# A change to a kernel

A Trainium2 kernel in raw Bass. Each change is traced through the code before it is run; then its result is given, and at the end why.

## The inputs

From the reference program:

~~~python
D_MODEL = 1024
BATCH = 1
SEQ = 1024
DEPTH = 2
GRID_W = 64
EPS = 1e-6
A_HEADS = 8
A_HEAD_DIM = D_MODEL // 16
A_WIDTH = A_HEADS * A_HEAD_DIM
CONV_WIDTH = 3
B_GROUPS = 4
B_GROUP_DIM = D_MODEL // 8
B_WIDTH = B_GROUPS * B_GROUP_DIM
EVEN_IN = 4 * A_WIDTH + 2 * B_WIDTH
EVEN_MIX = A_WIDTH + B_WIDTH
HEAD_DIM = 128
N_HEADS = D_MODEL // HEAD_DIM
N_KV_HEADS = N_HEADS // 4
Q_WIDTH = N_HEADS * HEAD_DIM
KV_WIDTH = N_KV_HEADS * HEAD_DIM
ODD_IN = 2 * Q_WIDTH + 2 * KV_WIDTH
ROPE_THETA = 10000.0
Q_BLOCK = 128
N_EVEN = (DEPTH + 1) // 2
N_ODD = DEPTH // 2
DEPTH_2 = 1
D_MIX = 2 * D_MODEL
D_POOL = D_MIX // 2
D_MLSTM = D_MIX - D_POOL
POOL_WINDOWS = (2, 4, 8, 16)
N_POOL_GROUPS = len(POOL_WINDOWS)
POOL_GROUP_DIM = D_POOL // N_POOL_GROUPS
N_HEADS_2 = 4
HEAD_DIM_2 = D_MLSTM // N_HEADS_2
QKV_BLOCK = 4
N_QKV_BLOCKS = D_MLSTM // QKV_BLOCK
CONV_WIDTH_2 = 5
CHUNK = 128
N_DIRS = 2
NEG_INF = -1e30
_drawn_inputs = setup_inputs
def setup_inputs(seed=0):
    out = dict(first_inputs(seed))
    for name, value in second_inputs(seed + 1).items():
        if name != "x":
            out[name + "_2"] = value
    return out
def setup_inputs(seed=0):
    import zlib
    import numpy as np
    out = dict(_drawn_inputs(seed))
    spreads = {}
    factors = {'norm_odd': 8.0, 'q_gain': 8.0, 'k_gain': 8.0, 'conv_b_2': 4.996}
    for name, (base, spread) in spreads.items():
        noise = np.random.default_rng([zlib.crc32(name.encode()), seed]).standard_normal(out[name].shape)
        drawn = base * np.exp(spread * noise) if base else spread * noise
        out[name] = __import__('jax').numpy.asarray(drawn.astype(out[name].dtype))
    for name, factor in factors.items():
        out[name] = (out[name] * factor).astype(out[name].dtype)
    return out
~~~

## The kernel

This version passes the check below. Parts that the changes do not touch are left out, as marked.

~~~python
from contextlib import ExitStack
import numpy as np
import concourse.bass as bass
from concourse import mybir
P = 128
S = 1024
D = 1024
KT = D // P
HALF = 512
EPS = 1e-6
F32 = mybir.dt.float32
F32R = mybir.dt.float32r
# ... lines 13 to 20 left out
SCORE_SCALE = float(P) ** -0.5
WINDOWS = (2, 4, 8, 16)
PAD = 8
MH = 4
MD = 256
VE = MD + 1
CH = S // P
NDIR = 2
# ... lines 29 to 31 left out
BASE = np.cumsum([0, EVEN_IN, EVEN_OUT, ODD_IN, ODD_OUT, SEC_IN, SEC_OUT]).tolist()
# ... lines 33 to 41 left out
def linker(eng, step):
    count = {}
    def link(instruction, semaphore=None):
        semaphore = step if semaphore is None else semaphore
        instruction.then_inc(semaphore, 1)
        count[id(semaphore)] = count.get(id(semaphore), 0) + 1
        eng.wait_ge(semaphore, count[id(semaphore)])
    def signal(semaphore):
        eng.sem_inc(semaphore, 1)
        count[id(semaphore)] = count.get(id(semaphore), 0) + 1
    return link, signal
def build(nc, x_t, weight_units, channel_params, ident_in, dft_d, dft_s, rope, edge, masks, block_mask,
          qkv_blocks, gate_w, gate_b, pool_w, reset_mask, out):
    ctx = ExitStack()
    with ctx:
        def sem(name):
            return ctx.enter_context(nc.semaphore(name))
# ... lines 59 to 71 left out
        def keep(name, shape, dt=F32):
            tensor = nc.alloc_sbuf_tensor_at(name, shape, dt, offset=at[0])
            size = 4
            for n in shape[1:]:
                size *= n
            at[0] += -(-size // 32) * 32
            assert at[0] <= nc.sbuf_usable_end, name
            return tensor
        par = keep("par", [P, N_PARAMS])
        ident = keep("ident", [P, P])
        ones = keep("ones", [P, P])
        eps_col = keep("eps_col", [P, 1])
# ... lines 84 to 90 left out
        def col(name, i=0):
            return par[:, PARAMS[name] + i:PARAMS[name] + i + 1]
# ... lines 93 to 159 left out
        u_rows = keep("u_rows", [P, KT, S + 4])
        c_rows = keep("c_rows", [P, KT, S])
# ... lines 162 to 164 left out
        sz_p = keep("sz_p", [P, S])
        y_d_start = at[0]
        y_d = keep("y_d", [P, 2, S])
# ... lines 168 to 178 stand in the diff
        assert at[0] <= phase_start
        h_tok = [nc.alloc_sbuf_tensor_at(f"h_tok{h}", [P, CH, MD], F32, offset=phase_start + 8 * h * S)
                 for h in range(MH)]
        at[0] = phase_start + 4 * KT * (2 * S + 4)
        bd = keep("bd", [P, 3, KT, P])
        blocks_e = keep("blocks_e", [P, 3, KT, 4])
        bmask_e = keep("bmask_e", [P, 32])
# ... lines 186 to 195 stand in the diff
        assert at[0] <= y_d_start
        at[0] = y_d_start + 4 * 2 * S
# ... lines 198 to 208 left out
        v_tok = keep("v_tok", [P, 2, CH, VE])
        k_w = keep("k_w", [P, NDIR, MD])
        out_e = keep("out_e", [P, 2, S])
        bm_b = keep("bm_b", [P, NDIR, S])
# ... lines 213 to 220 left out
        pair = [ctx.enter_context(nc.psum_tensor(f"pair{i}", [P, S], F32)) for i in range(2)]
        aux = ctx.enter_context(nc.psum_tensor("aux", [P, 4 * HALF], F32))
# ... lines 223 to 231 left out
        pair_free = [sem(f"pair_free{i}") for i in range(2)]
# ... lines 233 to 242 left out
        y_stored = [sem(f"y_stored{i}") for i in range(2)]
# ... lines 244 to 265 left out
        consts_e, rows_in = sem("consts_e"), sem("rows_in")
        rows_clear, bm_made, row_act, row_dve = sem("rows_clear"), sem("bm_made"), sem("row_act"), sem("row_dve")
        g_made, g_moved, decay_in = sem("g_made"), sem("g_moved"), sem("decay_in")
        gt_done, gt_ready, bd_ready = sem("gt_done"), sem("gt_ready"), sem("bd_ready")
        bm_loaded, bm_ready = sem("bm_loaded"), sem("bm_ready")
        prep_done, prep_act, ones_made = sem("prep_done"), sem("prep_act"), sem("ones_made")
        st_done, e_ready, wt_made, ab_done = sem("st_done"), sem("e_ready"), sem("wt_made"), sem("ab_done")
        kw_ready, upd_done, state_ready, acp_ready, h_done = (
# ... lines 274 to 279 stand in the diff
            return unit if unit < BASE[5] else BASE[5] + (unit - BASE[5]) // 2
        def last_unit(job):
# ... lines 282 to 284 left out
        OP0 = {"even": 0, "y1": KT, "odd": 2 * KT, "y2": 3 * KT, "in": 4 * KT, "y3": 5 * KT}
        UNIT0 = {"even": BASE[0], "y1": BASE[1], "odd": BASE[2], "y2": BASE[3], "in": BASE[4], "y3": BASE[5]}
# ... lines 287 to 290 left out
        def stored(layer, n):
            return 16 * (STORED[layer][n % 2] + n // 2 + 1)
        def back(layer, k):
            before = {"y1": 0, "y2": int(k < THROUGH["y1"]),
                      "y3": int(k % KT < THROUGH["y1"]) + int(k % KT < THROUGH["y2"])}[layer]
            return 16 * (before + k // KT + 1)
        def side_bank(h, n):
            if h >= 1:
# ... lines 299 to 305 stand in the diff
        def _(sp):
            loaded = [0]
            def weights_to(n):
                for u in range(loaded[0], min(n, UNITS)):
                    if u >= 3:
                        sp.wait_ge(w_split, u - 2)
                    if u == 0:
                        sp.dma_start(w_raw[:, 0, 0:HALF], weight_units[0][:, 0:HALF]).then_inc(w_first, 16)
                        sp.dma_start(xa[:, 0, :], x_t[0]).then_inc(x_loaded[0], 16)
                        sp.dma_start(w_raw[:, 0, HALF:S], weight_units[0][:, HALF:S]).then_inc(w_loaded[0], 16)
# ... lines 316 to 318 left out
            def store_y(layer, n, buf):
                if n < THROUGH[layer]:
                    sp.wait_ge(y_made, Y0[layer] + n + 1)
                    sp.dma_start(Y_DRAM[layer][n], buf[:, n % 2, :]).then_inc(y_stored[n % 2], 16)
            def load_y(layer, k, buf, slots):
                sp.wait_ge(y_stored[k % 2], stored(layer, k))
# ... lines 325 to 334 left out
            sp.dma_start(ident[:, :], ident_in).then_inc(consts, 16)
            sp.dma_start(tab_d[:, :, :], dft_d).then_inc(tables_in, 16)
            sp.dma_start(tab_s[:, :, :, :], dft_s).then_inc(tables_in, 16)
            for j in range(AB):
# ... lines 339 to 341 left out
                if j == 2:
                    sp.wait_ge(rstd_ready, 1)
                    for k in range(THROUGH["y1"]):
                        sp.wait_ge(y_stored[k % 2], stored("y1", k))
# ... lines 346 to 364 left out
            sp.dma_start(blocks_d[:, :, :, :], qkv_blocks[1]).then_inc(consts_d, 16)
# ... lines 366 to 386 left out
            def load_bm(h):
                if h >= 1:
                    sp.wait_ge(wt_made, NDIR * h)
# ... lines 390 to 392 left out
            sp.wait_ge(y_made, Y0["y3"] + KT)
            sp.wait_ge(gate_stored, 16)
            sp.wait_ge(rows_clear, 2)
            for d in range(NDIR):
                sp.dma_start(i_row[32 * d:32 * d + MH, :],
                             gate_dram[MH * d:MH * d + MH, :]).then_inc(rows_in, 16)
# ... lines 399 to 405 stand in the diff
                weights_to(min(BASE[4] + 28 + t, BASE[5] + 3))
                sp.wait_ge(mz_ready, t + 1)
# ... lines 408 to 421 left out
                if t == KT - 3:
                    sp.wait_ge(g_moved, 16 * 12)
# ... lines 424 to 430 stand in the diff
                for t in range(2):
                    if h >= 1:
                        sp.wait_ge(y_made, Y0["y3"] + KT + 2 * h + t - 1)
# ... lines 434 to 437 left out
            load_mz(0)
            for h in range(MH):
# ... lines 440 to 446 stand in the diff
                if h >= 1:
                    for t in range(2):
                        store_y("y3", KT + 2 * (h - 1) + t, out_e)
                    load_mz(h)
            for k in range(4, 6):
                load_y("y3", k, xf, KT)
# ... lines 453 to 457 left out
            for k in range(KT):
                sp.wait_ge(op_ready, OP0["y3"] + max(q for q in range(THROUGH["y3"]) if q % KT == k) + 1)
                sp.dma_start(xf[:, k, :], x2_dram[k]).then_inc(x_loaded[k], 16)
            sp.wait_ge(op_ready, OP0["y3"] + 2 * KT)
# ... lines 462 to 470 left out
        def _(pool):
            def split(u):
                if u == 0:
                    pool.wait_ge(w_first, 16)
                    pool.tensor_copy(w_hi[:, 0, 0:HALF], w_raw[:, 0, 0:HALF]).then_inc(w_half, 1)
                    pool.wait_ge(w_half, 1)
                    pool.tensor_tensor(w_lo[:, 0, 0:HALF], w_raw[:, 0, 0:HALF], w_hi[:, 0, 0:HALF],
                                       ALU.subtract).then_inc(w_half, 1)
                    pool.wait_ge(w_loaded[0], 16)
                    pool.tensor_copy(w_hi[:, 0, HALF:S], w_raw[:, 0, HALF:S]).then_inc(w_hi_done, 1)
                    pool.wait_ge(w_hi_done, 1)
                    pool.tensor_tensor(w_lo[:, 0, HALF:S], w_raw[:, 0, HALF:S], w_hi[:, 0, HALF:S],
                                       ALU.subtract).then_inc(w_split, 1)
# ... lines 484 to 490 left out
                pool.tensor_tensor(w_lo[:, u % 2, :], w_raw[:, u % 3, :], w_hi[:, u % 2, :],
                                   ALU.subtract).then_inc(w_split, 1)
            def mask(h):
                pool.wait_ge(bm_loaded, 32 * (h + 1))
                for d in range(NDIR):
                    rows = bm_b[:, d, :].rearrange("p (c s) -> p c s", c=CH)
                    pool.tensor_tensor(rows, rows, mask_sb[:, d, :].unsqueeze(1).broadcast_to([P, CH, P]),
                                       ALU.add).then_inc(bm_ready, 1)
            def norm_low(op0):
                for k in range(1, KT, 2):
                    pool.wait_ge(hi_ready, op0 + k + 1)
                    pool.tensor_tensor(op_lo[:, k, :], stage_n[:, k % 4, :], op_hi[:, k, :],
                                       ALU.subtract).then_inc(low_made, 1)
            for u in range(BASE[5]):
# ... lines 505 to 511 stand in the diff
            for h in range(1, MH):
                mask(h)
# ... lines 514 to 516 left out
        def _(pe):
            def unit(u, job, hi, lo, layer, kt0=0, wait_operand=False, first=True, last=True):
                pe.wait_ge(w_split, u + 1)
                if first and job >= 2:
                    pe.wait_ge(pair_free[job % 2], job // 2)
# ... lines 522 to 691 left out
            pe.wait_ge(pair_free[0], (BASE[2] + 4) // 2)
            pe.wait_ge(pair_free[1], (BASE[2] + 4) // 2)
# ... lines 694 to 762 left out
            for g in range(4):
                for i in range(4):
# ... lines 765 to 767 left out
                    if i >= 2:
# ... lines 769 to 771 left out
                        if 2 * g + m >= 1:
                            pe.wait_ge(y_made, Y0["y3"] + 2 * g + m)
                        for half in range(2):
                            cols = slice(half * HALF, (half + 1) * HALF)
                            for k in range(2):
                                mm = pe.matmul(aux[:, cols], pw_sb[:, g % 2, k, m * P:(m + 1) * P],
                                               pooled[:, k, cols], start=(k == 0), stop=(k == 1))
# ... lines 779 to 826 stand in the diff
                for c in range(CH):
# ... lines 828 to 836 stand in the diff
                    c = n if d == 0 else CH - 1 - n
                    g = NDIR * CH * h + m
                    ks = NDIR * (CH - 1) * h + m
# ... lines 840 to 853 stand in the diff
                        pe.wait_ge(kw_ready, ks + 1)
                        if ks >= 1:
                            pe.wait_ge(state_ready, ks)
                        for i in range(2):
                            o = aux[:, 2 * HALF + i * HALF:2 * HALF + i * HALF + VE]
# ... lines 859 to 878 stand in the diff
            mm.then_inc(ht_done, 2)
            pe.wait_ge(acp_ready, NDIR * CH * MH)
            pe.wait_ge(h_done, NDIR * CH * MH)
            for e in range(KT):
                for i in range(2):
                    unit(BASE[5] + 2 * e + i, BASE[5] + e, o_hi, o_lo, "y3", kt0=KT * i,
                         wait_operand=(e == 0), first=(i == 0), last=(i == 1))
            final_stats(acc_f, sq_f[:, (KT - 1) % 2, :], aux[:, 0:S])
        @block.scalar
        def _(act):
            link, signal = linker(act, act_step)
# ... lines 890 to 1002 left out
            def exponentials(t):
# ... lines 1004 to 1006 left out
                link(act.activation(prob[:, t % 2, :], aux[:, (t % 2) * S:(t % 2 + 1) * S], ACT.Exp,
                                     bias=stat_b[:, t % 2, 0:1], scale=SCORE_SCALE,
# ... lines 1009 to 1073 left out
            for g in range(4):
                for i in range(2):
# ... lines 1076 to 1082 left out
                    if n == 2:
                        act.wait_ge(gate_done, 1)
                        act.wait_ge(consts_d, 80)
                        link(act.activation(gate_rows[:, :], aux[0:16, 2 * HALF:4 * HALF], ACT.Identity,
                                             bias=gb_sb[:, :]), gate_ready)
                for i in range(2):
# ... lines 1089 to 1091 left out
                    if n >= 1:
                        act.wait_ge(y_made, Y0["y3"] + n)
# ... lines 1094 to 1103 left out
            def gate_factors():
                d0, d1 = slice(0, MH), slice(32, 32 + MH)
                act.wait_ge(row_dve, 1)
                link(act.activation(b_row[d0, :], t_row[d0, :], ACT.Exp, scale=-1.0))
                link(act.activation(b_row[d1, :], reversed_row(t_row[d1, :]), ACT.Exp, scale=-1.0))
                link(act.activation(dec_row[d0, :], dec_tmp[d0, :], ACT.Exp))
                link(act.activation(dec_row[d1, :], reversed_row(dec_tmp[d1, :]), ACT.Exp))
                act.wait_ge(row_dve, 2)
                link(act.activation(t_row[d0, :], f_row[d0, :], ACT.Exp))
                link(act.activation(t_row[d1, :], reversed_row(f_row[d1, :]), ACT.Exp))
# ... lines 1114 to 1119 stand in the diff
                if t < 2:
                    act.wait_ge(y_stored[t], stored("y3", KT - 2 + t))
                else:
                    act.wait_ge(mz_stored[t % 2], 16 * (t // 2))
                link(act.activation(y_d[:, t % 2, :], pair[u % 2][:, :], ACT.Silu), mz_ready)
                signal(pair_free[u % 2])
                if t == 0:
# ... lines 1127 to 1188 stand in the diff
                y_hi("y3", k, xf[:, k % KT, :] if k < THROUGH["y3"] else out_e[:, k % 2, :], o_hi)
            norm_squares(3, xf, sq_f, acc_f, 2 * KT)
            norm_ahead()
            norm_rstd(5, aux[:, 0:S], rstd_f)
        @block.vector
        def _(dve):
            link, signal = linker(dve, dve_step)
# ... lines 1196 to 1250 left out
            for j in range(AB):
# ... lines 1252 to 1290 left out
                if j >= 1:
                    dve.wait_ge(y_stored[0], stored("y1", 2 * j - 2))
# ... lines 1293 to 1302 left out
                if j >= 1:
                    dve.wait_ge(y_stored[1], stored("y1", 2 * j - 1))
# ... lines 1305 to 1400 left out
            def gate_values(n):
                h, m = n // 4, n % 4
                dve.wait_ge(pv_done, n + 1)
                if m == 0:
                    dve.wait_ge(szq_ready, h + 1)
                    if h >= 2:
                        dve.wait_ge(y_stored[h % 2], stored("y2", h - 2))
# ... lines 1408 to 1489 left out
            for g, w in enumerate(WINDOWS):
                left = (w - 1) // 2
                right = w - 1 - left
                for i in range(2):
                    n = 2 * g + i
                    dve.wait_ge(px_ready, n + 1)
                    src, length, span, b = pool_pad[:, :], S + 2 * PAD, 1, 0
                    while span < w:
                        length -= span
                        dst = conv_acc[:, b, 0:length]
                        link(dve.tensor_tensor(dst, src[:, 0:length], src[:, span:span + length], ALU.add))
                        src, b, span = conv_acc[:, b, :], 1 - b, 2 * span
# ... lines 1502 to 1511 left out
                for i in range(2):
# ... lines 1513 to 1515 left out
                    if n >= 2:
                        dve.wait_ge(y_stored[n % 2], stored("y3", n - 2))
# ... lines 1518 to 1544 left out
            signal(bm_made)
            signal(row_dve)
            def by_chunk(row):
                return row[:, :].rearrange("p (c s) -> p c s", c=CH)
            link(dve.tensor_tensor(by_chunk(f_row), by_chunk(f_row),
                                 mp_row[:, :].unsqueeze(2).broadcast_to([36, CH, P]), ALU.add))
            signal(row_dve)
# ... lines 1552 to 1564 stand in the diff
                link(dve.memset(v_tok[:, b, :, MD:VE], 1.0))
            signal(ones_made)
            dve.wait_ge(decay_in, 16)
            def weigh_scores(h, d):
# ... lines 1569 to 1586 stand in the diff
                c = n if d == 0 else CH - 1 - n
                r = MH * d + h
                if n < CH - 1:
                    dve.wait_ge(upd_done, ks + 1)
                    upd = aux[:, 2 * HALF:4 * HALF].rearrange("p (i e) -> p i e", i=2)[:, :, 0:VE]
                    if n == 0:
                        link(dve.tensor_copy(state[:, d, :, :], upd), state_ready)
                    else:
                        link(dve.scalar_tensor_tensor(out=state[:, d, :, :], in0=state[:, d, :, :],
# ... lines 1596 to 1638 stand in the diff
                dve.wait_ge(mz_in[i], 16 * (h + 1))
# ... lines 1640 to 1675 stand in the diff
            for i in range(2):
                out_gain(MH - 1, i, aux[:, i * S:(i + 1) * S])
            for k in range(3, 6):
                y_low(k)
            for i in range(2):
                out_gate(MH - 1, i)
# ... lines 1682 to 1696 left out
def _tables():
# ... lines 1698 to 1700 left out
    scale = 1.0 / np.sqrt(S * P)
# ... lines 1702 to 1732 left out
        cols, k0 = b if isinstance(b, tuple) else (b, 0)
# ... lines 1734 to 1764 left out
    params = {"norm_even": by_block(a["norm_even"][0]), "conv_w": taps(a["conv_w"][0]),
              "norm_odd": by_block(a["norm_odd"][0]), "final_norm": by_block(a["final_norm"]),
              "norm_in": by_block(a["norm_in_g_2"][0]), "norm_out": by_block(a["norm_out_g_2"]),
              "q_gain": np.stack([a["q_gain"][0][pair_order], a["q_gain"][0][np.roll(pair_order, P // 2)]], 1),
              "k_gain": np.stack([a["k_gain"][0][pair_order], a["k_gain"][0][np.roll(pair_order, P // 2)]], 1),
              "pool_scale": by_block(a["pool_scale_2"][0]), "conv_w2": taps(a["conv_w_2"][0]),
# ... lines 1771 to 1790 left out
~~~

## The check

Each version is built for the chip and then run in the instruction-level simulator with its race detector on. The run must end, and the outputs must be finite and agree with the reference within bounds. A version can fail by a data race, a semaphore race, a deadlock, NaN or inf, wrong values, a read of memory that it has not written, or a refusal by the build. The simulator fills memory that was never written with NaN and refuses most reads of bytes that still belong to an earlier tile.

## Change 1, to the kernel above

~~~diff
--- before.py
+++ after.py
@@ -168,11 +168,10 @@
         pw_sb = keep("pw_sb", [P, 2, 2, MD])
         gate_rows = keep("gate_rows", [16, S])
         at[0] = op_start
-        q_t = keep("q_t", [P, 2, 2, S])
         kw_t = keep("kw_t", [P, 2, 2, S])
         k_tok = keep("k_tok", [P, 2, CH, MD])
         state = keep("state", [P, NDIR, 2, VE])
-        num_a = keep("num_a", [P, NDIR, VE])
+        num_a = keep("num_a", [P, 2, NDIR, VE])
         assert at[0] <= op_start + 4 * S * (2 * KT - 2)
         at[0] = op_start + 4 * S * (2 * KT - 2)
         mz_sb = keep("mz_sb", [P, 2, S])
@@ -186,10 +185,12 @@
         mask_sb = keep("mask_sb", [P, NDIR, P])
         g_tok = keep("g_tok", [P, CH, 32])
         decay_b = keep("decay_b", [P, 2 * MH, CH])
-        small = keep("small", [P, NDIR, 4])
+        e_pair = keep("e_pair", [P, MH, CH, NDIR])
+        small = keep("small", [P, 2, NDIR])
         bn6 = keep("bn6", [P, CH, 6])
         bn2 = keep("bn2", [P, CH, 2])
         rstd_h = keep("rstd_h", [P, CH])
+        shift_h = keep("shift_h", [P, CH])
         rows_start = at[0]
         i_row = keep("i_row", [36, S])
         f_row = keep("f_row", [36, S])
@@ -274,6 +275,8 @@
             sem("kw_ready"), sem("upd_done"), sem("state_ready"), sem("acp_ready"), sem("h_done"))
         ht_read = sem("ht_read")
         bn_ready, rh_ready, ln_done, ht_done = sem("bn_ready"), sem("rh_ready"), sem("ln_done"), sem("ht_done")
+        bd_made, m_done, num_done, shift_ready, even_done, skip_ready = (
+            sem("bd_made"), sem("m_done"), sem("num_done"), sem("shift_ready"), sem("even_done"), sem("skip_ready"))
         mz_in = [sem(f"mz_in{i}") for i in range(2)]
         out_made, out_stored = sem("out_made"), [sem(f"out_stored{i}") for i in range(2)]
         def job_of(unit):
@@ -299,7 +302,9 @@
                 return pair[1][:, 0:HALF]
             return (pair[1][:, 0:HALF], pair[1][:, HALF:S], aux[:, 0:HALF], aux[:, HALF:S],
                     pair[0][:, 0:HALF], pair[0][:, HALF:S])[n]
-        PREP_AT, SCORES_AT, WEIGHTS_AT, LN_AT, TURN_AT = 0, 8, 9, 2, (11, 13)
+        PREP = 6
+        FACTOR_AT, LN_AT, DECAY_AT, SCORES_AT, TURN_AT = 2, (4, 5), 6, 8, (6, 7)
+        WEIGHTS_AFTER, GAIN_AFTER, GATE_AFTER = (4, 6), (3, 3), (4, 5)
         ROWS_AT = 2
         block = ctx.enter_context(nc.Block())
         @block.sync
@@ -399,7 +404,8 @@
                 sp.dma_start(f_row[32 * d:32 * d + MH, :],
                              gate_dram[8 + MH * d:8 + MH * d + MH, :]).then_inc(rows_in, 16)
             sp.dma_start(reset_row[:, :], reset_mask).then_inc(rows_in, 16)
-            sp.dma_start(blocks_e[:, :, :, :], qkv_blocks[0]).then_inc(consts_e, 16)
+            sp.dma_start(blocks_e[:, 0:2, :, :], qkv_blocks[1][:, 0:2, :, :]).then_inc(consts_e, 16)
+            sp.dma_start(blocks_e[:, 2, :, :], qkv_blocks[0][:, 2, :, :]).then_inc(consts_e, 16)
             sp.dma_start(bmask_e[:, :], block_mask).then_inc(consts_e, 16)
             sp.dma_start(mask_sb[:, :, :], masks).then_inc(consts_e, 16)
             for t in range(KT):
@@ -424,7 +430,6 @@
                     sp.dma_start(decay_b[:, :, :].rearrange("p r c -> p (r c)"),
                                  decay_dram.rearrange("r c -> (r c)").rearrange("(a n) -> a n", a=1)
                                  .broadcast_to([P, 2 * MH * CH])).then_inc(decay_in, 16)
-                if t == KT - 2:
                     sp.wait_ge(gt_ready, 1)
                     load_bm(0)
             def load_mz(h):
@@ -440,7 +445,7 @@
                 if h + 1 < MH:
                     load_bm(h + 1)
                 else:
-                    sp.wait_ge(prep_done, 8 * MH)
+                    sp.wait_ge(prep_done, PREP * MH)
                     sp.wait_ge(y_made, Y0["y3"] + KT + 2 * (MH - 2))
                     for k in range(4):
                         load_y("y3", k, xf, KT)
@@ -505,7 +510,7 @@
                 split(u)
                 if u - 1 == BASE[4]:
                     norm_low(OP0["in"])
-            pool.wait_ge(consts_e, 48)
+            pool.wait_ge(consts_e, 64)
             mask(0)
             for u in range(BASE[5], BASE[5] + 2):
                 split(u)
@@ -779,48 +784,50 @@
                         mm.then_inc(mix_done, 1)
             for t in range(KT):
                 unit(BASE[4] + 24 + t, BASE[4] + 24 + t, op_hi, op_lo, "in")
-                if t == KT - 2:
+                if t == KT - 3:
                     pe.wait_ge(g_moved, 16 * 12)
                     for c in range(CH):
                         mm = pe.transpose(aux[:, c * 32:(c + 1) * 32], g_rows[:, c * P:(c + 1) * P],
                                           ident[0:32, 0:32])
                     mm.then_inc(gt_done, 1)
+                if t == KT - 2:
+                    pe.wait_ge(bd_made, 1)
+                    for i in range(KT):
+                        mm = pe.matmul(aux[:, S + i * P:S + (i + 1) * P], bd[:, 1, i, :], bd[:, 0, i, :],
+                                       start=True, stop=True)
+                    mm.then_inc(m_done, 1)
             pe.wait_ge(bd_ready, 1)
             pe.wait_ge(gt_ready, 1)
-            pe.wait_ge(pair_free[(BASE[5] - 1) % 2], (BASE[5] - 1) // 2 + 1)
-            pe.wait_ge(pair_free[(BASE[5] - 2) % 2], (BASE[5] - 2) // 2 + 1)
             def prepare(h, n):
                 if h == 0 and n >= 2:
-                    pe.wait_ge(prep_act, n - 1)
+                    pe.wait_ge(prep_act, n if n >= 4 else n - 1)
                 if h >= 1 and n >= 1:
-                    pe.wait_ge(prep_act, 8 * h + n)
+                    pe.wait_ge(prep_act, PREP * h + n)
                 if h >= 1 and n == 0:
                     pe.wait_ge(wt_made, NDIR * h)
-                    if h >= 3:
-                        pe.wait_ge(ht_read, 2 * (h - 2))
-                o = aux[:, S:2 * S] if h == 0 and n % 2 else aux[:, 0:S]
-                if n < 4:
+                o = aux[:, S:2 * S] if h == 0 and n in (1, 3, 4, 5) else aux[:, 0:S]
+                if n < 2:
                     for half in range(2):
                         cols = slice(half * HALF, (half + 1) * HALF)
-                        mm = pe.matmul(o[:, cols], bd[:, n // 2, 2 * h + n % 2, :],
-                                       c_rows[:, 2 * h + n % 2, cols], start=True, stop=True)
+                        mm = pe.matmul(o[:, cols], bd[:, 0, 2 * h + n, :],
+                                       c_rows[:, 2 * h + n, cols], start=True, stop=True)
                 else:
                     for c in range(4):
                         chunk = 4 * (n % 2) + c
                         for i in range(2):
-                            if n < 6:
-                                x = c_rows[:, 2 * h + i, chunk * P:(chunk + 1) * P]
+                            dst = o[:, c * MD + i * P:c * MD + (i + 1) * P]
+                            if n < 4:
+                                mm = pe.matmul(dst, u_rows[:, 2 * h + i, 2 + chunk * P:2 + (chunk + 1) * P],
+                                               bd[:, 2, 2 * h + i, :], start=True, stop=True)
                             else:
-                                x = u_rows[:, 2 * h + i, 2 + chunk * P:2 + (chunk + 1) * P]
-                            mm = pe.matmul(o[:, c * MD + i * P:c * MD + (i + 1) * P], x,
-                                           bd[:, 1 if n < 6 else 2, 2 * h + i, :], start=True, stop=True)
+                                mm = pe.transpose(dst, kw_t[:, h % 2, i, chunk * P:(chunk + 1) * P], ident[:, :])
                 mm.then_inc(prep_done, 1)
             def head_scores(h):
-                pe.wait_ge(prep_act, 8 * h + 8)
+                pe.wait_ge(prep_act, 3 if h == 0 else PREP * (h + 1))
                 for c in range(CH):
                     for i in range(2):
                         mm = pe.matmul(aux[:, c * P:(c + 1) * P], kw_t[:, h % 2, i, c * P:(c + 1) * P],
-                                       q_t[:, h % 2, i, c * P:(c + 1) * P], start=(i == 0), stop=(i == 1))
+                                       c_rows[:, 2 * h + i, c * P:(c + 1) * P], start=(i == 0), stop=(i == 1))
                 mm.then_inc(st_done, 1)
             def turn_head(h, i, o):
                 pe.wait_ge(ln_done, h + 1)
@@ -828,9 +835,13 @@
                     mm = pe.transpose(o[:, c * P:(c + 1) * P], h_tok[h][:, c, i * P:(i + 1) * P],
                                       ident[:, :])
                 mm.then_inc(ht_done, 1)
-            for n in range(8):
+            for n in range(4):
                 prepare(0, n)
             head_scores(0)
+            for n in range(4, PREP):
+                prepare(0, n)
+            pe.wait_ge(pair_free[(BASE[5] - 1) % 2], (BASE[5] - 1) // 2 + 1)
+            pe.wait_ge(pair_free[(BASE[5] - 2) % 2], (BASE[5] - 2) // 2 + 1)
             for h in range(MH):
                 for m in range(NDIR * CH):
                     n, d = m // 2, m % 2
@@ -840,14 +851,16 @@
                     if m < NDIR:
                         pe.wait_ge(wt_made, NDIR * h + m + 1)
                     if g >= 2:
-                        pe.wait_ge(h_done, g - 1)
+                        pe.wait_ge(acp_ready, g - 1)
                     mm = pe.matmul(pair[0][:, d * HALF:d * HALF + VE], kw_t[:, h % 2, d, c * P:(c + 1) * P],
                                    v_tok[:, h % 2, c, :], start=True, stop=True)
                     if n >= 1:
                         pe.wait_ge(state_ready, NDIR * ((CH - 1) * h + n - 1) + d + 1)
+                        if NDIR * (CH - 1) * h + m > NDIR + 1:
+                            pe.wait_ge(num_done, NDIR * (CH - 1) * h + m - NDIR - 1)
                         for i in range(2):
                             mm = pe.matmul(pair[1][:, d * HALF:d * HALF + VE],
-                                           q_t[:, h % 2, i, c * P:(c + 1) * P], state[:, d, i, :],
+                                           c_rows[:, 2 * h + i, c * P:(c + 1) * P], state[:, d, i, :],
                                            start=(i == 0), stop=(i == 1))
                     mm.then_inc(ab_done, 1)
                     if n < CH - 1:
@@ -859,20 +872,25 @@
                             mm = pe.matmul(o, k_w[:, d, i * P:(i + 1) * P], v_tok[:, h % 2, c, :],
                                            start=True, stop=True)
                         mm.then_inc(upd_done, 1)
-                    if h + 1 < MH and PREP_AT <= m < PREP_AT + 8:
-                        prepare(h + 1, m - PREP_AT)
-                    if h + 1 < MH and m == SCORES_AT:
-                        head_scores(h + 1)
+                    if h + 1 < MH and m < PREP:
+                        prepare(h + 1, m)
                     if h >= 1 and m in TURN_AT:
                         if m == TURN_AT[0]:
-                            pe.wait_ge(wt_made, NDIR * min(h + 2, MH))
+                            pe.wait_ge(prep_act, PREP * min(h + 2, MH))
                         else:
                             pe.wait_ge(ht_read, 2 * h - 1)
                         turn_head(h - 1, TURN_AT.index(m), aux[:, 0:S])
+                    if h + 1 < MH and m == SCORES_AT:
+                        if h >= 1:
+                            pe.wait_ge(ht_read, 2 * h)
+                        head_scores(h + 1)
             pe.wait_ge(ht_read, 2 * (MH - 1))
             pe.wait_ge(state_ready, NDIR * (CH - 1) * MH)
             for c in range(CH):
-                pe.wait_ge(ln_done, MH + c)
+                if c % 2:
+                    pe.wait_ge(ln_done, MH + c // 2)
+                else:
+                    pe.wait_ge(even_done, c // 2 + 1)
                 for i in range(2):
                     mm = pe.transpose(aux[:, i * S + c * P:i * S + (c + 1) * P],
                                       h_tok[MH - 1][:, c, i * P:(i + 1) * P], ident[:, :])
@@ -1114,6 +1132,46 @@
                 act.wait_ge(row_dve, 3)
                 link(act.activation(f_row[d0, :], i_row[d0, :], ACT.Exp))
                 link(act.activation(f_row[d1, :], reversed_row(i_row[d1, :]), ACT.Exp), g_made)
+            def take(h, n):
+                act.wait_ge(prep_done, PREP * h + n + 1)
+                if h >= 2 and n == 0:
+                    act.wait_ge(ab_done, NDIR * CH * (h - 1))
+                    act.wait_ge(upd_done, NDIR * (CH - 1) * (h - 1))
+                src = aux[:, S:2 * S] if h == 0 and n in (1, 3, 4, 5) else aux[:, 0:S]
+                b = h % 2
+                chunks = slice(4 * (n % 2), 4 * (n % 2) + 4)
+                if n < 2:
+                    dst = kw_t[:, b, n, :]
+                elif n < 4:
+                    act.wait_ge(ones_made, 1)
+                    dst = v_tok[:, b, chunks, 0:MD]
+                    src = src.rearrange("p (c d) -> p c d", c=4)
+                else:
+                    dst = k_tok[:, b, chunks, :].rearrange("p c d -> p (c d)")
+                link(act.activation(dst, src, ACT.Copy), prep_act)
+            def weigh_keys(h, m):
+                n, d = m // 2, m % 2
+                ks = NDIR * (CH - 1) * h + m
+                c = n if d == 0 else CH - 1 - n
+                if ks >= 2:
+                    act.wait_ge(upd_done, ks - 1)
+                r = 16 + MH * d + h
+                link(act.activation(k_w[:, d, :], k_tok[:, h % 2, c, :], ACT.Copy, scale=g_tok[:, c, r:r + 1]),
+                     kw_ready)
+            def decayed(h, q):
+                d, c = q // CH, q % CH
+                if q == 0:
+                    act.wait_ge(gt_ready, 1)
+                if c == 0:
+                    act.wait_ge(bm_ready, NDIR * h + d + 1)
+                r = MH * d + h
+                cols = slice(c * P, (c + 1) * P)
+                link(act.activation(bm_b[:, d, cols], bm_b[:, d, cols], ACT.Exp,
+                                     bias=g_tok[:, c, r:r + 1]), e_ready)
+            def head_factor(h):
+                act.wait_ge(bn_ready, h + 1)
+                link(act.activation(rstd_h[:, :], bn2[:, :, 1], ACT.Ln, bias=eps_col[:, :]))
+                link(act.activation(rstd_h[:, :], rstd_h[:, :], ACT.Exp, scale=-0.5), rh_ready)
             for t in range(KT):
                 u = BASE[4] + 24 + t
                 wait_job(act, u)
@@ -1127,62 +1185,57 @@
                     log_sigmoid()
                 if t == ROWS_AT:
                     gate_factors()
-            def take(h, n):
-                act.wait_ge(prep_done, 8 * h + n + 1)
-                if h >= 2 and n == 0:
-                    act.wait_ge(ab_done, NDIR * CH * (h - 1))
-                    act.wait_ge(upd_done, NDIR * (CH - 1) * (h - 1))
-                    act.wait_ge(kw_ready, NDIR * (CH - 1) * (h - 1))
-                src = aux[:, S:2 * S] if h == 0 and n % 2 else aux[:, 0:S]
-                b = h % 2
-                chunks = slice(4 * (n % 2), 4 * (n % 2) + 4)
-                if n < 4:
-                    dst = (q_t if n < 2 else kw_t)[:, b, n % 2, :]
-                elif n < 6:
-                    dst = k_tok[:, b, chunks, :].rearrange("p c d -> p (c d)")
-                else:
-                    act.wait_ge(ones_made, 1)
-                    dst = v_tok[:, b, chunks, 0:MD]
-                    src = src.rearrange("p (c d) -> p c d", c=4)
-                link(act.activation(dst, src, ACT.Copy), prep_act)
-            def decayed(h, q):
-                d, c = q // CH, q % CH
-                if q == 0:
-                    act.wait_ge(gt_ready, 1)
-                if c == 0:
-                    act.wait_ge(bm_ready, NDIR * h + d + 1)
-                r = MH * d + h
-                cols = slice(c * P, (c + 1) * P)
-                link(act.activation(bm_b[:, d, cols], bm_b[:, d, cols], ACT.Exp,
-                                     bias=g_tok[:, c, r:r + 1]), e_ready)
-            def head_factor(h):
-                act.wait_ge(bn_ready, h + 1)
+                if t == KT - 2:
+                    for q in range(NDIR * CH):
+                        decayed(0, q)
+            def norm_step(h, c):
+                if c == 0 or h == MH - 1 and c == 1:
+                    act.wait_ge(shift_ready, h + 1)
+                link(act.activation(h_tok[h][:, c, :], h_tok[h][:, c, :], ACT.Identity,
+                                     bias=shift_h[:, c:c + 1], scale=rstd_h[:, c:c + 1]))
+                if c == CH - 1 or h == MH - 1:
+                    signal(ln_done)
+            def out_skip(h, i):
+                n = 2 * h + i
                 if h >= 1:
-                    act.wait_ge(ln_done, h)
-                link(act.activation(rstd_h[:, :], bn2[:, :, 1], ACT.Ln, bias=eps_col[:, :]))
-                link(act.activation(rstd_h[:, :], rstd_h[:, :], ACT.Exp, scale=-0.5), rh_ready)
-            for n in range(8):
+                    act.wait_ge(y_stored[i], stored("y3", KT + 2 * h - 2 + i))
+                link(act.activation(out_e[:, i, :], c_rows[:, n, :], ACT.Copy, scale=col("skip", n)), skip_ready)
+            for n in range(PREP):
                 take(0, n)
-                for q in (2 * n, 2 * n + 1):
-                    decayed(0, q)
+            for m in range(NDIR):
+                weigh_keys(0, m)
             for h in range(MH):
                 for m in range(NDIR * CH):
-                    d = m % 2
+                    n, d = m // 2, m % 2
                     g = NDIR * CH * h + m
                     act.wait_ge(ab_done, g + 1)
-                    if g >= 2:
-                        act.wait_ge(h_done, g - 1)
-                    link(act.activation(num_a[:, d, :], pair[0][:, d * HALF:d * HALF + VE],
+                    if g >= 4:
+                        act.wait_ge(h_done, g - 3)
+                    link(act.activation(num_a[:, n % 2, d, :], pair[0][:, d * HALF:d * HALF + VE],
                                          ACT.Copy), acp_ready)
-                    if h + 1 < MH and PREP_AT <= m < PREP_AT + 8:
-                        take(h + 1, m - PREP_AT)
-                    if h >= 1 and m == 1:
+                    if 1 <= m < NDIR * (CH - 1) - 1:
+                        weigh_keys(h, m + 1)
+                    elif m >= NDIR * (CH - 1) and h + 1 < MH:
+                        weigh_keys(h + 1, m - NDIR * (CH - 1))
+                    if h + 1 < MH and m < PREP:
+                        take(h + 1, m)
+                    if h >= 1 and m == FACTOR_AT:
                         head_factor(h - 1)
-                    if h + 1 < MH and 2 <= m < 10:
-                        decayed(h + 1, 2 * (m - 2))
-                        decayed(h + 1, 2 * (m - 2) + 1)
+                    if h >= 1 and m in LN_AT:
+                        for q in range(CH // 2):
+                            norm_step(h - 1, CH // 2 * LN_AT.index(m) + q)
+                    if h >= 1 and m < 2:
+                        out_skip(h - 1, m)
+                    if h + 1 < MH and 0 <= m - DECAY_AT < 6:
+                        first = 3 * (m - DECAY_AT)
+                        for q in range(first, min(first + 3, NDIR * CH)):
+                            decayed(h + 1, q)
             link(act.activation(ln_ahead[:, :], eps_col[:, :], ACT.Ln, bias=eps_col[:, :]))
+            for i in range(2):
+                out_skip(MH - 1, i)
             head_factor(MH - 1)
+            for c in range(1, CH, 2):
+                norm_step(MH - 1, c)
             act.wait_ge(h_done, NDIR * CH * MH)
             act.wait_ge(upd_done, NDIR * (CH - 1) * MH)
             for k in range(2 * KT):
@@ -1552,13 +1605,18 @@
             link(dve.tensor_tensor(by_chunk(i_row), by_chunk(i_row),
                                  end_row[:, :].unsqueeze(2).broadcast_to([36, CH, P]), ALU.add))
             signal(row_dve)
-            dve.wait_ge(consts_e, 48)
+            dve.wait_ge(consts_e, 64)
             for i in range(3 * KT):
                 block_diagonal(bd[:, i // KT, i % KT, :], blocks_e[:, i // KT, i % KT, :], bmask_e)
-            ks = bd[:, 1, :, :].rearrange("p a b -> p (a b)")
-            link(dve.tensor_scalar(ks, ks, float(MD) ** -0.5, None, ALU.mult), bd_ready)
+            signal(bd_made)
             dve.wait_ge(gt_done, 1)
             link(dve.tensor_copy(g_tok[:, :, :].rearrange("p a b -> p (a b)"), aux[:, 0:CH * 32]), gt_ready)
+            for d in range(NDIR):
+                lowest = g_tok[:, :, 24 + MH * d:24 + MH * (d + 1)].rearrange("p c h -> p h c")
+                link(dve.tensor_copy(e_pair[:, :, :, d], lowest if d == 0 else lowest[:, :, ::-1]))
+            dve.wait_ge(m_done, 1)
+            link(dve.tensor_scalar(bd[:, 0, :, :].rearrange("p a b -> p (a b)"), aux[:, S:2 * S],
+                                   float(MD) ** -0.5, None, ALU.mult), bd_ready)
             dve.wait_ge(mz_stored[0], 16 * KT // 2)
             dve.wait_ge(mz_stored[1], 16 * KT // 2)
             for b in range(2):
@@ -1569,18 +1627,7 @@
                 dve.wait_ge(st_done, h + 1)
                 dve.wait_ge(e_ready, NDIR * CH * h + CH * (d + 1))
                 link(dve.tensor_tensor(kw_t[:, h % 2, d, :], aux[:, 0:S], bm_b[:, d, :], ALU.mult), wt_made)
-            def weigh_keys(h, m):
-                n, d = m // 2, m % 2
-                ks = NDIR * (CH - 1) * h + m
-                c = n if d == 0 else CH - 1 - n
-                if m == 0:
-                    dve.wait_ge(prep_act, 8 * h + 8)
-                if ks >= 2:
-                    dve.wait_ge(upd_done, ks - 1)
-                r = 16 + MH * d + h
-                link(dve.tensor_scalar(k_w[:, d, :], k_tok[:, h % 2, c, :], g_tok[:, c, r:r + 1], None,
-                                ALU.mult), kw_ready)
-            def finish(h, m):
+            def add_parts(h, m):
                 n, d = m // 2, m % 2
                 g = NDIR * CH * h + m
                 ks = NDIR * (CH - 1) * h + m
@@ -1596,43 +1643,44 @@
                                                scalar=decay_b[:, r, c:c + 1], in1=upd,
                                                op0=ALU.mult, op1=ALU.add), state_ready)
                 dve.wait_ge(acp_ready, g + 1)
-                num = num_a[:, d, :]
+                num = num_a[:, n % 2, d, :]
                 if n >= 1:
                     dve.wait_ge(ab_done, g + 1)
                     link(dve.scalar_tensor_tensor(out=num, in0=pair[1][:, d * HALF:d * HALF + VE],
                                                 scalar=g_tok[:, c, 8 + r:9 + r], in1=num,
-                                                op0=ALU.mult, op1=ALU.add))
-                link(dve.tensor_scalar(small[:, d, 2:3], num[:, MD:VE], -1.0, g_tok[:, c, 24 + r:25 + r],
-                                     ALU.mult, ALU.max))
-                link(dve.tensor_tensor(small[:, d, 0:1], small[:, d, 2:3], num[:, MD:VE], ALU.max))
-                link(dve.reciprocal(small[:, d, 1:2], small[:, d, 0:1]))
-                if n < CH // 2:
-                    link(dve.tensor_scalar(h_tok[h][:, c, :], num[:, 0:MD], small[:, d, 1:2], None,
-                                    ALU.mult), h_done)
-                else:
-                    link(dve.scalar_tensor_tensor(out=h_tok[h][:, c, :], in0=num[:, 0:MD],
-                                           scalar=small[:, d, 1:2], in1=h_tok[h][:, c, :],
-                                           op0=ALU.mult, op1=ALU.add), h_done)
-                    link(dve.bn_stats(bn6[:, c, :], h_tok[h][:, c, :]))
+                                                op0=ALU.mult, op1=ALU.add), num_done)
+            def divide(h, n):
+                den = num_a[:, n % 2, :, MD]
+                link(dve.scalar_tensor_tensor(out=small[:, 0, :], in0=den, scalar=-1.0, in1=e_pair[:, h, n, :],
+                                              op0=ALU.mult, op1=ALU.max))
+                link(dve.tensor_tensor(small[:, 0, :], small[:, 0, :], den, ALU.max))
+                link(dve.reciprocal(small[:, 1, :], small[:, 0, :]))
+                for d in range(NDIR):
+                    c = n if d == 0 else CH - 1 - n
+                    num = num_a[:, n % 2, d, 0:MD]
+                    if n < CH // 2:
+                        link(dve.tensor_scalar(h_tok[h][:, c, :], num, small[:, 1, d:d + 1], None,
+                                        ALU.mult), h_done)
+                    else:
+                        link(dve.scalar_tensor_tensor(out=h_tok[h][:, c, :], in0=num,
+                                               scalar=small[:, 1, d:d + 1], in1=h_tok[h][:, c, :],
+                                               op0=ALU.mult, op1=ALU.add), h_done)
+                        link(dve.bn_stats(bn6[:, c, :], h_tok[h][:, c, :]))
             def norm_sums():
                 for c in range(CH):
                     link(dve.bn_aggr(bn2[:, c, :], bn6[:, c, :]))
                 signal(bn_ready)
-            def norm_step(h, c):
-                if c == 0:
-                    dve.wait_ge(rh_ready, h + 1)
-                link(dve.tensor_scalar(h_tok[h][:, c, :], h_tok[h][:, c, :], bn2[:, c, 0:1],
-                                      rstd_h[:, c:c + 1], ALU.subtract, ALU.mult))
-                if c == CH - 1 or h == MH - 1:
-                    signal(ln_done)
-            def out_skip(h, i):
-                n = 2 * h + i
-                if h >= 1:
-                    dve.wait_ge(y_stored[i], stored("y3", KT + 2 * h - 2 + i))
-                link(dve.tensor_scalar(out_e[:, i, :], c_rows[:, n, :], col("skip", n), None, ALU.mult))
+            def norm_shift(h):
+                dve.wait_ge(rh_ready, h + 1)
+                link(dve.scalar_tensor_tensor(out=shift_h[:, :], in0=bn2[:, :, 0], scalar=-1.0, in1=rstd_h[:, :],
+                                              op0=ALU.mult, op1=ALU.mult), shift_ready)
+            def norm_even(c):
+                link(dve.tensor_scalar(h_tok[MH - 1][:, c, :], h_tok[MH - 1][:, c, :], bn2[:, c, 0:1],
+                                      rstd_h[:, c:c + 1], ALU.subtract, ALU.mult), even_done)
             def out_gain(h, i, src):
                 n = 2 * h + i
                 dve.wait_ge(ht_done, n + 1)
+                dve.wait_ge(skip_ready, n + 1)
                 link(dve.scalar_tensor_tensor(out=out_e[:, i, :], in0=src, scalar=col("mh_norm", n),
                                             in1=out_e[:, i, :], op0=ALU.mult, op1=ALU.add), ht_read)
             def out_gate(h, i):
@@ -1640,36 +1688,29 @@
                 link(dve.tensor_tensor(out_e[:, i, :], out_e[:, i, :], mz_sb[:, i, :], ALU.mult), y_made)
             for d in range(NDIR):
                 weigh_scores(0, d)
-            for m in range(2):
-                weigh_keys(0, m)
             for h in range(MH):
-                for m in range(NDIR * CH):
-                    if 1 <= m < NDIR * (CH - 1) - 1:
-                        weigh_keys(h, m + 1)
-                    elif m >= NDIR * (CH - 1) and h + 1 < MH:
-                        weigh_keys(h + 1, m - NDIR * (CH - 1))
-                    finish(h, m)
-                    if h >= 1 and m == 0:
+                for n in range(CH):
+                    for d in range(NDIR):
+                        add_parts(h, NDIR * n + d)
+                    divide(h, n)
+                    if h >= 1 and n == 0:
                         norm_sums()
-                    if h + 1 < MH and 0 <= m - WEIGHTS_AT < NDIR:
-                        weigh_scores(h + 1, m - WEIGHTS_AT)
-                    if h >= 1 and LN_AT <= m < LN_AT + CH:
-                        norm_step(h - 1, m - LN_AT)
-                    if h >= 1:
-                        for i in range(2):
-                            if m == TURN_AT[i] - 2:
-                                out_skip(h - 1, i)
-                            if m == TURN_AT[i]:
-                                out_gain(h - 1, i, aux[:, 0:S])
-                            if m == TURN_AT[i] + 1:
-                                out_gate(h - 1, i)
+                    if h >= 1 and n == 1:
+                        norm_shift(h - 1)
+                    for i in range(2):
+                        if h >= 1 and n == GAIN_AFTER[i]:
+                            out_gain(h - 1, i, aux[:, 0:S])
+                        if h >= 1 and n == GATE_AFTER[i]:
+                            out_gate(h - 1, i)
+                        if h + 1 < MH and n == WEIGHTS_AFTER[i]:
+                            weigh_scores(h + 1, i)
             norm_sums()
             def y_low(k):
                 low(k, xf[:, k % KT, :] if k < THROUGH["y3"] else out_e[:, k % 2, :], OP0["y3"], o_hi, o_lo)
-            for c in range(CH):
-                norm_step(MH - 1, c)
-            for i in range(2):
-                out_skip(MH - 1, i)
+            norm_shift(MH - 1)
+            for c in range(0, CH, 2):
+                norm_even(c)
+            dve.wait_ge(skip_ready, 2 * MH)
             y_low(0)
             for k in (1, 2):
                 y_low(k)
~~~

### Trace

1. Hunks in order.
 - SBUF: `q_t` goes; `num_a` becomes [P,2,NDIR,VE]; `e_pair` and `shift_h` are new; `small` is reshaped.
 - Semaphores: `bd_made, m_done, num_done, shift_ready, even_done, skip_ready`. Schedule constants change, with `PREP = 6`.
 - SP: `blocks_e` is loaded in two parts (`qkv_blocks[1]` for 0:2, `qkv_blocks[0]` for 2); `load_bm(0)` moves to t == KT-3; the prep wait becomes `PREP * MH`.
 - Pool: `consts_e` threshold becomes 64.
 - PE: gate transpose at KT-3; a product of `bd` blocks into `aux[:, S:2S]` at KT-2; six prepares per head; scores against `c_rows`; `head_scores(0)` between prepares 3 and 4; new recurrence waits; last-head turn split by parity.
 - ACT: `take`, `weigh_keys`, `decayed`, `head_factor` move; normalisation and skip come here.
 - DVE: `bd_ready` after the product, `e_pair`, `add_parts`/`divide`, `norm_shift`, a new loop.

2. Space. The region from `op_start` holds kw_t 16384, k_tok 16384, state 4112 and num_a 4112 bytes. That is about 41 KB against 4*1024*14 = 57344, so its assert holds. The other region grows by about 256 + 32 bytes; its total stands partly in lines left out.

3. Algebra. Before, q = Bq^T c and k = Bk^T c, so a score is c_k^T Bk Bq^T c_q. The new product `pe.matmul(..., bd[:, 1, i, :], bd[:, 0, i, :])` is bd1^T bd0. If `qkv_blocks[1]` carries transposed blocks, this is Bk Bq^T = M. Then `kw_t` is M^T c and kw_t^T c_rows is c_k^T M c_q. The state is built from `k_tok`, the transpose of `kw_t`, and is read with `c_rows`, so it is consistent. The scale MD**-0.5 is applied in the copy into `bd[:, 0]`. The layout of `qkv_blocks[1]` is made in lines left out.

4. Constants. `consts_e` gets four DMAs of 16, which is 64; both waiters use 64. This closes.

5. Does the new tail of the in-projection deadlock? PE at t=5 waits `g_moved`, then raises `gt_done`. DVE signals `bd_made` before its `gt_done` wait, so PE at t=6 passes `bd_made` and raises `m_done`. ACT at t=6 runs `decayed(0, q)`, which needs `gt_ready` (DVE, after PE t=5) and `bm_ready` (Pool). Pool needs `split(BASE[5]-1)`, whose buffer is that of PE unit t=5, and `bm_loaded` from SP at t=5. SP needs `mz_ready` 6 and `gt_ready`. Neither needs ACT t=6 to finish. PE t=7 uses the pair that ACT t=5 freed. No cycle shows.

6. Prepares of head 0 and `aux`. Slot 0:S is used by n=0,2 and the scores; slot S:2S by n=1,3,4,5. n=2 waits `prep_act` 1, n=3 waits 2, the scores wait 3, n=4 waits 4, n=5 waits 5. Each wait covers the previous drain of its slot. n=1 follows `bd_ready`, which is the reader of the M product. PSUM order closes.

7. SBUF contents of `kw_t` in head 0. Prepares 4 and 5 now run `pe.transpose(dst, kw_t[:, h % 2, i, chunk * P:(chunk + 1) * P], ident[:, :])`, reading `kw_t[:, 0, 0]` and `kw_t[:, 0, 1]`. In the earlier code `k_tok` came from `c_rows` and `bd`, so nothing but the scores read the keys out of `kw_t` before its reuse. Who writes `kw_t` next? DVE, `weigh_scores`: `tensor_tensor(kw_t[:, h % 2, d, :], aux[:, 0:S], bm_b[:, d, :], ALU.mult)`. This writes the weighted scores over the keys.

8. Is that write held until prepares 4 and 5 finish? PE order for head 0 is
`for n in range(4): prepare(0, n)`, then `head_scores(0)`, then `for n in range(4, PREP): prepare(0, n)`.
`head_scores(0)` ends with `mm.then_inc(st_done, 1)`, so `st_done` is 1 before either transpose batch is issued. The whole body of `weigh_scores` is printed: it waits `st_done >= h + 1` = 1 and `e_ready >= NDIR*CH*h + CH*(d+1)` = 8, then 16, then writes.

9. Could `e_ready` supply the missing order? All sixteen `decayed(0, q)` now run in ACT's t == KT-2 trip, before ACT's t=7 trip and before `take(0, 0)`. So `e_ready` is 16 before any prepare of head 0 is drained, and it holds nothing back. DVE's earlier waits are `decay_in`, `mz_stored` and `m_done`, all met before; `ones_made` is already signalled, since `take(0, 2)` waits for it and the scores wait `prep_act` 3. DVE therefore stands at `st_done`.

10. Trip by hand. `st_done` reaches 1. PE, with `prep_act` 4 soon or already met, starts the eight transposes of n=4, reading `kw_t[:, 0, 0, 0:512]` and `kw_t[:, 0, 1, 0:512]`. DVE starts writing `kw_t[:, 0, 0, 0:1024]` at the same time. n=5 must further wait `prep_act` 5, that is the ACT drain of n=4, and then reads `kw_t[:, 0, 0, 512:1024]`, by then probably weighted scores. The overview page of the Trainium skill states that engines run in parallel and that only semaphores order them. No semaphore raised by prepare 4 or 5 (`prep_done` 5 and 6) or its drain (`prep_act` 5 and 6) is waited on by DVE before this write. The read and the write of the same SBUF bytes are unordered.

11. Head 1 and after: `head_scores(h)` waits `PREP * (h + 1)`, so all six drains precede `st_done`. The transposes are finished there; the exposure is head 0 only.

12. Remaining places. `num_done` rises 14 per head; at h=0, m=4 PE waits for 1, which is m=2's read of the same half of `pair[1]`; at h=1, m=2 it waits for 13, which is m=14 of head 0. Good. `num_a` at g is written after `h_done` g-3, which covers the user of g-4 in the same slot. `head_scores(h+1)` at m=8 waits `ht_read` 2h, so `aux[:, 0:S]` is free. `e_pair` matches c = CH-1-n for d=1 through `[:, :, ::-1]`. `shift_h` is -mean times rstd, which fits the Identity bias. For the last head, odd chunks raise `ln_done` and even ones `even_done`, as PE waits.

13. Weighing. The build shows nothing illegal in printed lines, and no cycle was found. The overwrite in steps 7 to 10 exists on every schedule, because no chain links it to the transposes, and it is met at the start of the recurrence, before any output. Wrong keys would follow too, but the race detector should report the unordered access to `kw_t` first. The forecast is a data race on SBUF between PE's key transposes of head 0 and DVE's `weigh_scores(0, 0)`.

Verdict before the run: it fails with a data race (chance of passing: 4 in 100).

### Result

The version failed with a data race.

~~~text
RaceCondition: Single-core race (core 0)
WRITE(kw_t_117) without proper synchronization with prior op READ(kw_t_117) which is PE instruction #6385, but this WRITE is only synchronized with PE instructions through #6384.
Prior Instruction I-8385 :  PE Matmult wait:S[prep_act]>=4 out=[dt.float32@aux_set+1024:[[2048, 128], [1, 128]]] in=[dt.float32@ident_50_set:[[128, 128], [1, 128]], dt.float32@kw_t_117_set:[[4096, 128], [1, 128]]] start_tensor_calc=True stop_tensor_calc=True is_transpose=True tile_size=(128, 128) tile_position=(0, 0) 
Current Instruction I-14670 : DVE TensorTensor wait:S[e_ready]>=8 out=[dt.float32@kw_t_117_set:[[4096, 128], [1, 1024]]] in=[dt.float32@aux_set:[[2048, 128], [1, 1024]], dt.float32@bm_b_152_set:[[2048, 128], [1, 1024]]] op=AluOpType.mult  update:S[wt_made]++1
~~~

## Trying a fix

Steps 7 to 10 found this. PE #6385, waiting for `prep_act` 4, opens `prepare(0, 4)` and reads `kw_t`; DVE's I-14670 is `weigh_scores(0, 0)`, held only through #6384, the end of `head_scores(0)`. It must also wait for `prep_done` 6, which covers both transpose batches.

~~~diff
--- before.py
+++ after.py
@@ -1626,4 +1626,5 @@
             def weigh_scores(h, d):
                 dve.wait_ge(st_done, h + 1)
+                dve.wait_ge(prep_done, PREP * (h + 1))
                 dve.wait_ge(e_ready, NDIR * CH * h + CH * (d + 1))
                 link(dve.tensor_tensor(kw_t[:, h % 2, d, :], aux[:, 0:S], bm_b[:, d, :], ALU.mult), wt_made)
~~~

For head 0, `prep_done` 6 follows the last transpose of `kw_t`, so both writes come after every key read. For later heads `st_done` already implies the count. Prepares 4 and 5 need only ACT's takes, which do not await `wt_made`, so no cycle appears. No space or increment changes. The remaining risk is a later fault that the early stop hid, in the moved loads of `bm_b` or in memory laid out in left-out lines. Chance of passing: 80 in 100.

The patched version passed the check.

The pass confirms that the missing order was between the key transposes and DVE's overwrite; a chip run was not made. The patch cures the fault. Count 6 is exact for head 0, since both transpose batches read the block that `weigh_scores(0, 0)` overwrites, and redundant for later heads. Issuing `head_scores(0)` after prepares 4 and 5 would order it too, but takes back that part of the change.

## Why change 1 failed

The deciding rule is in the Trainium skill's overview: engines run in parallel, only semaphores order them, and unsynchronised access to the same memory is a real hazard. Before the change, `k_tok` came from `c_rows` and `bd`, so no prepare read `kw_t`, and `head_scores` waited for all eight drains. A chip could transpose half-overwritten keys (not run).

The trace in hindsight. The forecast was right. Step 8 decided it, though its words "before either transpose batch is issued" are too strong: `st_done` rises when the last score matmul completes, and PE may have issued transposes by then. What counts is that `st_done` is not ordered after the transposes. The decay factors cannot supply the order (step 9), and later heads were already ordered (step 11). The "by then probably weighted scores" of step 10 is a guess about timing that the message does not test. Steps 2 and 3 rest partly on left-out lines. The failing version was built and ran as far as the race, so its space asserts held. The patched version passed the value check with the layout of `qkv_blocks[1]` untouched, which bears out the assumption of step 3. Its pass also agrees with step 12, which found no other fault.

To carry over. When a change adds a new reader of a buffer that another engine later overwrites, check that the overwriter waits, directly or through a chain, for a semaphore increment made by that reader or ordered after it, above all where the reader is issued behind the instruction that raises the semaphore.
